# Schedule rework of a hybrid GLA/MoBA macaron layer: longer lead over the late norm, regrouped down projections, a reordered first mixed-product unit, and a new scratch for the squares

A Trainium2 kernel in Tile, reviewed for correctness before it was run.

## The reference

~~~python
import jax
import jax.numpy as jnp
from jax import lax
import numpy as np
D_MODEL = 2048
BATCH = 1
SEQ = 256
DEPTH = 1
D_FF = 5632
GLA_HEADS = 4
GLA_DK = 128
GLA_DV = 256
GLA_CHUNK = 64
GLA_GATE_RANK = 16
GLA_GATE_NORMALIZER = 16.0
MOBA_HEADS = 8
MOBA_HEAD_DIM = 128
MOBA_BLOCK = 256
MOBA_TOPK = 3
MOBA_QUERY_CHUNK = 16
ALIBI_MAX_BIAS = 8.0
NORM_EPS = 1e-6
GLA_QK_WIDTH = GLA_HEADS * GLA_DK
GLA_V_WIDTH = GLA_HEADS * GLA_DV
MOBA_WIDTH = MOBA_HEADS * MOBA_HEAD_DIM
MIX_WIDTH = GLA_V_WIDTH + MOBA_WIDTH
IN_SIZES = (GLA_QK_WIDTH, GLA_QK_WIDTH, GLA_V_WIDTH, GLA_V_WIDTH, GLA_GATE_RANK, MOBA_WIDTH, MOBA_WIDTH, MOBA_WIDTH)
IN_WIDTH = 2 * GLA_QK_WIDTH + 2 * GLA_V_WIDTH + GLA_GATE_RANK + 3 * MOBA_WIDTH
kernel_name = "hybrid_gla_moba_macaron_layer"
def rms_norm(x, w):
    xf = x.astype(jnp.float32)
    y = xf * lax.rsqrt(jnp.mean(xf * xf, axis=-1, keepdims=True) + NORM_EPS)
    return (y * w.astype(jnp.float32)).astype(x.dtype)
def swiglu(h, w_gate, w_up, w_down):
    return (jax.nn.silu(h @ w_gate) * (h @ w_up)) @ w_down
def alibi_slopes(n_heads):
    return jnp.exp2(-ALIBI_MAX_BIAS * jnp.arange(1, n_heads + 1, dtype=jnp.float32) / n_heads)
def gla_mixer(q, k, v, log_a, g, norm_w):
    B, S, H, dk = q.shape
    dv = v.shape[-1]
    C = GLA_CHUNK
    N = S // C
    def to_chunks(t):
        return t.reshape(B, N, C, H, t.shape[-1]).transpose(1, 0, 3, 2, 4)
    qc = to_chunks(q * (dk ** -0.5))
    kc = to_chunks(k)
    vc = to_chunks(v)
    Gc = jnp.cumsum(to_chunks(log_a.astype(jnp.float32)), axis=3)
    causal = jnp.tril(jnp.ones((C, C), dtype=bool))
    def step(state, inp):
        qn, kn, vn, Gn = inp
        inter = jnp.einsum('bhcd,bhde->bhce', qn * jnp.exp(Gn), state)
        diff = Gn[:, :, :, None, :] - Gn[:, :, None, :, :]
        decay = jnp.exp(jnp.where(causal[:, :, None], diff, -jnp.inf))
        scores = jnp.einsum('bhid,bhjd,bhijd->bhij', qn, kn, decay)
        intra = jnp.einsum('bhij,bhje->bhie', scores, vn)
        G_last = Gn[:, :, -1:, :]
        new_state = (jnp.exp(G_last[:, :, 0, :])[..., None] * state
                     + jnp.einsum('bhcd,bhce->bhde', kn * jnp.exp(G_last - Gn), vn))
        return new_state, inter + intra
    state0 = jnp.zeros((B, H, dk, dv), jnp.float32)
    _, o = lax.scan(step, state0, (qc, kc, vc, Gc))
    o = o.transpose(1, 0, 3, 2, 4).reshape(B, S, H, dv).astype(v.dtype)
    o = rms_norm(o, norm_w)
    return (o * jax.nn.silu(g)).reshape(B, S, H * dv)
def moba_mixer(q, k, v):
    B, S, H, hd = q.shape
    BS = MOBA_BLOCK
    QC = MOBA_QUERY_CHUNK
    NB = -(-S // BS)
    SP = NB * BS
    q = q.transpose(0, 2, 1, 3)
    k = k.transpose(0, 2, 1, 3)
    v = v.transpose(0, 2, 1, 3)
    pad = ((0, 0), (0, 0), (0, SP - S), (0, 0))
    kb = jnp.pad(k, pad).reshape(B, H, NB, BS, hd)
    vb = jnp.pad(v, pad).reshape(B, H, NB, BS, hd)
    qblk = jnp.arange(S) // BS
    kmean = jnp.mean(kb, axis=3)
    gate = jnp.einsum('bhsd,bhnd->bhsn', q, kmean).astype(jnp.float32)
    past = jnp.arange(NB)[None, :] < qblk[:, None]
    gate = jnp.where(past, gate, -jnp.inf)
    n_sel = min(MOBA_TOPK, NB)
    _, sel_idx = lax.top_k(gate, n_sel)
    sel_valid = sel_idx < qblk[:, None]
    slopes = alibi_slopes(H)
    scale = hd ** -0.5
    bi = jnp.arange(B)[:, None, None, None]
    hi = jnp.arange(H)[None, :, None, None]
    offs = jnp.arange(BS)
    def attend(c):
        start = c * QC
        q_c = lax.dynamic_slice_in_dim(q, start, QC, axis=2)
        idx_c = lax.dynamic_slice_in_dim(sel_idx, start, QC, axis=2)
        val_c = lax.dynamic_slice_in_dim(sel_valid, start, QC, axis=2)
        t = start + jnp.arange(QC)
        own = start // BS
        k_sel = kb[bi, hi, idx_c]
        v_sel = vb[bi, hi, idx_c]
        s_sel = idx_c[..., None] * BS + offs
        dist_sel = (t[:, None, None] - s_sel).astype(jnp.float32)
        l_sel = (jnp.einsum('bhqd,bhqnkd->bhqnk', q_c, k_sel).astype(jnp.float32) * scale
                 - slopes[None, :, None, None, None] * dist_sel)
        l_sel = jnp.where(val_c[..., None], l_sel, -jnp.inf)
        k_own = lax.dynamic_index_in_dim(kb, own, axis=2, keepdims=False)
        v_own = lax.dynamic_index_in_dim(vb, own, axis=2, keepdims=False)
        dist_own = t[:, None] - (own * BS + offs)[None, :]
        l_own = (jnp.einsum('bhqd,bhkd->bhqk', q_c, k_own).astype(jnp.float32) * scale
                 - slopes[None, :, None, None] * dist_own.astype(jnp.float32))
        l_own = jnp.where(dist_own >= 0, l_own, -jnp.inf)
        logits = jnp.concatenate([l_sel.reshape(B, H, QC, n_sel * BS), l_own], axis=-1)
        p = jax.nn.softmax(logits, axis=-1).astype(v.dtype)
        p_sel = p[..., :n_sel * BS].reshape(B, H, QC, n_sel, BS)
        p_own = p[..., n_sel * BS:]
        return (jnp.einsum('bhqnk,bhqnkd->bhqd', p_sel, v_sel)
                + jnp.einsum('bhqk,bhkd->bhqd', p_own, v_own))
    o = lax.map(attend, jnp.arange(S // QC))
    return o.transpose(1, 0, 3, 2, 4).reshape(B, S, H * hd)
def hybrid_mixer(h, w_in, w_decay_up, b_decay, gla_norm_w, w_out):
    B, S, _ = h.shape
    proj = h @ w_in
    points = []
    acc = 0
    for size in IN_SIZES[:-1]:
        acc += size
        points.append(acc)
    gq, gk, gv, gg, glr, mq, mk, mv = jnp.split(proj, points, axis=-1)
    log_a = jax.nn.log_sigmoid(glr @ w_decay_up + b_decay) / GLA_GATE_NORMALIZER
    gh = lambda t: t.reshape(B, S, GLA_HEADS, -1)
    mh = lambda t: t.reshape(B, S, MOBA_HEADS, -1)
    o_gla = gla_mixer(gh(gq), gh(gk), gh(gv), gh(log_a), gh(gg), gla_norm_w)
    o_moba = moba_mixer(mh(mq), mh(mk), mh(mv))
    return jnp.concatenate([o_gla, o_moba], axis=-1) @ w_out
def setup_inputs(seed: int = 0) -> dict:
    key = jax.random.key(seed)
    ks = jax.random.split(key, 18)
    L = DEPTH
    def normal(k, shape, fan_in):
        return jax.random.normal(k, shape, jnp.float32) * (fan_in ** -0.5)
    def gain(k, shape):
        return 1.0 + 0.05 * jax.random.normal(k, shape, jnp.float32)
    return {
        "x": jax.random.normal(ks[0], (BATCH, SEQ, D_MODEL), jnp.float32),
        "ffn1_pre_norm": gain(ks[1], (L, D_MODEL)),
        "ffn1_w_gate": normal(ks[2], (L, D_MODEL, D_FF), D_MODEL),
        "ffn1_w_up": normal(ks[3], (L, D_MODEL, D_FF), D_MODEL),
        "ffn1_w_down": normal(ks[4], (L, D_FF, D_MODEL), D_FF),
        "ffn1_post_norm": gain(ks[5], (L, D_MODEL)),
        "mix_pre_norm": gain(ks[6], (L, D_MODEL)),
        "w_in": normal(ks[7], (L, D_MODEL, IN_WIDTH), D_MODEL),
        "gla_w_decay_up": normal(ks[8], (L, GLA_GATE_RANK, GLA_QK_WIDTH), GLA_GATE_RANK),
        "gla_b_decay": 0.05 * jax.random.normal(ks[9], (L, GLA_QK_WIDTH), jnp.float32),
        "gla_out_norm": gain(ks[10], (L, GLA_DV)),
        "w_out": normal(ks[11], (L, MIX_WIDTH, D_MODEL), MIX_WIDTH),
        "mix_post_norm": gain(ks[12], (L, D_MODEL)),
        "ffn2_pre_norm": gain(ks[13], (L, D_MODEL)),
        "ffn2_w_gate": normal(ks[14], (L, D_MODEL, D_FF), D_MODEL),
        "ffn2_w_up": normal(ks[15], (L, D_MODEL, D_FF), D_MODEL),
        "ffn2_w_down": normal(ks[16], (L, D_FF, D_MODEL), D_FF),
        "ffn2_post_norm": gain(ks[17], (L, D_MODEL)),
    }
def reference(x, ffn1_pre_norm, ffn1_w_gate, ffn1_w_up, ffn1_w_down, ffn1_post_norm,
              mix_pre_norm, w_in, gla_w_decay_up, gla_b_decay, gla_out_norm, w_out, mix_post_norm,
              ffn2_pre_norm, ffn2_w_gate, ffn2_w_up, ffn2_w_down, ffn2_post_norm):
    h = x
    for l in range(DEPTH):
        f1 = swiglu(rms_norm(h, ffn1_pre_norm[l]), ffn1_w_gate[l], ffn1_w_up[l], ffn1_w_down[l])
        h = h + 0.5 * rms_norm(f1, ffn1_post_norm[l])
        m = hybrid_mixer(rms_norm(h, mix_pre_norm[l]), w_in[l], gla_w_decay_up[l],
                         gla_b_decay[l], gla_out_norm[l], w_out[l])
        h = h + rms_norm(m, mix_post_norm[l])
        f2 = swiglu(rms_norm(h, ffn2_pre_norm[l]), ffn2_w_gate[l], ffn2_w_up[l], ffn2_w_down[l])
        h = h + 0.5 * rms_norm(f2, ffn2_post_norm[l])
    return h
_drawn_inputs = setup_inputs
def setup_inputs(seed=0):
    import zlib
    import numpy as np
    out = dict(_drawn_inputs(seed))
    spreads = {}
    factors = {'gla_b_decay': 4.357, 'ffn2_post_norm': 3.577}
    for name, (base, spread) in spreads.items():
        noise = np.random.default_rng([zlib.crc32(name.encode()), seed]).standard_normal(out[name].shape)
        drawn = base * np.exp(spread * noise) if base else spread * noise
        out[name] = jnp.asarray(drawn.astype(out[name].dtype))
    for name, factor in factors.items():
        out[name] = (out[name] * factor).astype(out[name].dtype)
    return out
~~~

## The kernel before

This version passed the check below.

~~~python
from collections import deque
from contextlib import ExitStack
import numpy as np
import concourse.bass as bass
import concourse.tile as tile
from concourse import mybir
from concourse._compat import with_exitstack
F32 = mybir.dt.float32
F32R = mybir.dt.float32r
AF = mybir.ActivationFunctionType
ALU = mybir.AluOpType
AX = mybir.AxisListType
PSUM = bass.MemoryType.PSUM
P = 128
D = 2048
KT = D // P
S = 256
NT = S // P
FF = 5632
NB = FF // 512
EPS = 1e-6
HG, DK, DV = 4, 128, 256
HM, HD = 8, 128
CH = 64
RANK = 16
GATE_NORM = 16.0
LEVELS = (1, 2, 4, 8, 16, 32, 64)
NL = len(LEVELS) + 1
NEG = -1.0e30
RAW = 5
RING = 8
NQ = 2
LEAD = 4
IZ = 5
DOWN_FFN = ((0, 8), (8, 16), (16, 24), (24, 32), (32, 42), (42, 44))
DOWN_MIX = ((0, 14), (14, 16))
FFN = [("up", 0, ()), ("up", 1, ()), ("up", 2, ())]
for _g in range(4):
    for _i, _ms in enumerate(((0, 1), (2, 3))):
        FFN += [("down", _g, _ms), ("up", 3 + 2 * _g + _i, ())]
FFN += [("down", 4, range(4)), ("down", 5, range(4))]
UNIT = [("q", 0), ("s", 4), ("s", 12), ("s", 5), ("s", 13), ("q", 1), ("s", 6), ("s", 14), ("s", 7), ("s", 15)]
@with_exitstack
def layer(ctx, tc, xT, x, wn, wpo, cst, msk, bdec, wup, wglr, gu1, dn1, win, wo, gu2, dn2, out):
    nc = tc.nc
    V, A, T, SY = nc.vector, nc.scalar, nc.tensor, nc.sync
    const = ctx.enter_context(tc.tile_pool(name="const", bufs=1))
    ring = ctx.enter_context(tc.tile_pool(name="ring", bufs=1))
    big = ctx.enter_context(tc.tile_pool(name="big", bufs=1))
    small = ctx.enter_context(tc.tile_pool(name="small", bufs=2))
    ps = ctx.enter_context(tc.tile_pool(name="ps", bufs=4, space=PSUM))
    source, forms = [], []
    def plan(src):
        forms.append(("w", len(source)))
        source.append(src)
    def plan_quad(w11, w12, w22, w21):
        forms.extend((kind, len(source)) for kind in ("w11", "t1", "t3", "w22", "t2", "w21", "t4"))
        source.extend((w11, w12, w22, w21))
    def plan_down(w, g, ms):
        n = w.shape[0] // 4
        a, b = g
        for m in ms:
            for i in range(a // 2, b // 2):
                plan(w[m * n + i])
    def plan_up(gu, b):
        gu = gu[b * 16:b * 16 + 16]
        if b == 0:
            for i in range(16):
                plan(gu[i])
            return
        for kind, i in UNIT:
            if kind == "q":
                plan_quad(gu[i], gu[8 + i], gu[8 + NQ + i], gu[NQ + i])
            else:
                plan(gu[i])
    def plan_ffn(gu, dn):
        for kind, i, ms in FFN:
            if kind == "up":
                plan_up(gu, i)
            else:
                plan_down(dn, DOWN_FFN[i], ms)
    plan_ffn(gu1, dn1)
    for i in range(96):
        plan(win[i])
    for g in DOWN_MIX:
        plan_down(wo, g, range(4))
    plan_ffn(gu2, dn2)
    raws, ready, sums = [], [], []
    read, used, freed = [0], [0], [0]
    sum_pool = [None]
    def load(cuts=1):
        i = len(raws)
        n = source[i].shape[-1]
        raw = ring.tile([P, 1024], F32, name="raw", bufs=RAW)
        w = n // cuts
        for c in range(0, n, w):
            SY.dma_start(raw[:, c:c + w], source[i][:, c:c + w])
        raws.append(raw)
    def split(w, cuts=1):
        hi = ring.tile([P, 1024], F32R, name="whi", bufs=RING)
        lo = ring.tile([P, 1024], F32R, name="wlo", bufs=RING)
        n = 1024 // cuts
        for c in range(0, 1024, n):
            c = slice(c, c + n)
            A.activation(hi[:, c], w[:, c], AF.Copy)
            V.tensor_tensor(lo[:, c], w[:, c], hi[:, c].bitcast(F32), ALU.subtract)
        ready.append((hi, lo))
    def added(name, a, b):
        t = sum_pool[0].tile([P, 1024], F32, name=name, tag="sum", bufs=2)
        V.tensor_tensor(t, a, b, ALU.add)
        sums.append(t)
    NEEDS = {"w": 1, "w11": 2, "t1": 3, "t3": 3, "w22": 3, "t2": 3, "w21": 4, "t4": 4}
    ENDS = {"w": 1, "w11": 1, "t1": 1, "t3": 2, "w22": 3, "t2": 3, "w21": 4, "t4": 4}
    def can_prep():
        i = len(ready)
        if i >= len(forms) or i - freed[0] >= RING:
            return False
        kind, r = forms[i]
        return len(raws) >= r + NEEDS[kind] and (kind[0] != "t" and kind != "w11" or sum_pool[0] is not None)
    def prep(cuts=1):
        kind, r = forms[len(ready)]
        w = raws[r:r + 4]
        if kind == "w" or kind == "w11":
            if kind == "w11":
                added("t1", w[0], w[1])
            split(w[0], cuts)
        elif kind == "t1":
            added("t2", sums[-1], w[2])
            split(sums[-2])
        elif kind == "t3":
            added("t3", w[1], w[2])
            split(sums[-1])
        elif kind == "w22":
            split(w[2])
        elif kind == "t2":
            split(sums[-2])
        elif kind == "w21":
            V.tensor_tensor(sums[-2], sums[-2], w[3], ALU.add)
            split(w[3])
        else:
            split(sums[-2])
        read[0] = r + ENDS[kind]
    def ahead():
        more = True
        while more:
            more = False
            while len(raws) < min(len(source), read[0] + RAW):
                load()
            if can_prep():
                prep()
                more = True
    def take():
        i = used[0]
        used[0] += 1
        ahead()
        got, ready[i] = ready[i], None
        return got
    def done():
        freed[0] += 1
        ahead()
    side = deque()
    def step():
        while side:
            try:
                return next(side[0])
            except StopIteration:
                side.popleft()
    def idle(n):
        for _ in range(n):
            yield
    def flush():
        while side:
            step()
    def warm(x):
        A.activation(small.tile([P, 1], F32, name="warm"), x, AF.Sqrt)
    eps = const.tile([P, 1], F32, name="eps")
    V.memset(eps, EPS)
    warm(eps)
    wns = const.tile([P, 50], F32, name="wns")
    SY.dma_start(wns, wn)
    wpre = [wns[:, i * KT:(i + 1) * KT] for i in range(3)]
    wgla = wns[:, 48:50]
    h = big.tile([P, NT, D], F32, name="h")
    xh = big.tile([P, KT, 2 * S], F32R, name="xh")
    f = big.tile([P, 4, NT, 512], F32, name="f")
    cs = const.tile([P, 256], F32, name="cs")
    ident, ones = cs[:, 0:128], cs[:, 128:256]
    def post_weight(wpost, i, scale, half):
        n = D // 2
        SY.dma_start(wpost, bass.AP(tensor=wpo.tensor, offset=wpo.offset + i * D + half * n, ap=[[0, P], [1, n]]))
        if scale != 1.0:
            A.activation(wpost, wpost, AF.Copy, scale=scale)
    def pt():
        return ps.tile([P, 2, 512], F32, name="pt")
    def refined(root, v):
        w = root.shape[-1]
        t = lambda name: small.tile([P, w], F32, name=name + str(w), bufs=4)
        r0, a, rc = t("rs_r"), t("rs_a"), t("rs_c")
        V.reciprocal(r0, root)
        V.tensor_tensor(a, r0, r0, ALU.mult)
        V.tensor_tensor(a, a, v, ALU.mult)
        V.scalar_tensor_tensor(rc, a, 1.5, r0, op0=ALU.add, op1=ALU.mult)
        return rc
    def rstd_tok(parts, n):
        t = lambda name: small.tile([P, 1], F32, name=name, bufs=4)
        ss, s, v = t("rt_q"), t("rt_s"), t("rt_v")
        V.tensor_reduce(ss, parts, AX.X, ALU.add)
        A.activation(s, ss, AF.Sqrt, bias=eps, scale=1.0 / n)
        V.tensor_scalar(v, ss, -0.5 / n, -0.5 * EPS, op0=ALU.mult, op1=ALU.add)
        return refined(s, v)
    def row_of(cols):
        p = pt()
        row = p[:, 0, 0:len(cols) * P]
        for j, c in enumerate(cols):
            T.matmul(row[:, j * P:(j + 1) * P], c.to_broadcast([P, P]), ident, start=True, stop=True)
        return row
    def rstd(groups, n):
        w = len(groups) * NT
        p = pt()
        col = p[:, 0, 0:w]
        for j in range(w):
            parts = groups[j // NT]
            c = slice(j % NT * P, (j % NT + 1) * P)
            for i, q in enumerate(parts):
                T.matmul(p[:, 0, j:j + 1], q[:, c], ones[:, 0:1], start=i == 0, stop=i == len(parts) - 1)
        s = small.tile([P, w], F32, name="rs_s")
        v = small.tile([P, w], F32, name="rs_v")
        A.activation(s, col, AF.Sqrt, bias=eps, scale=1.0 / n)
        V.tensor_scalar(v, col, -0.5 / n, -0.5 * EPS, op0=ALU.mult, op1=ALU.add)
        rc = refined(s, v)
        return row_of([rc[:, j:j + 1] for j in range(w)])
    def rb(r, n):
        return r[:, None, :].to_broadcast([P, n, S])
    def mm4(p2, hi, lo, k0, first, last):
        hv, lv = (x.rearrange("p (k c) -> p k c", k=2) for x in (hi, lo))
        for k in range(2):
            a = xh[:, k0 + k, :]
            for j in range(4):
                o = p2[j // 2][:, j % 2]
                c = slice(j * P, (j + 1) * P)
                T.matmul(o, hv[:, k, c], a, start=first and k == 0, stop=False)
                T.matmul(o[:, S:], lv[:, k, c], a[:, 0:S], start=False, stop=last and k == 1)
    def xrhs(k):
        return xh[:, k, :]
    def mmt(o, t, slot, ks, first, last, lhs):
        hv, lv = (x.rearrange("p (k c) -> p k c", k=2) for x in slot)
        for i, k in enumerate(ks):
            a = lhs(k)
            hi, lo = a[:, t * P:(t + 1) * P], a[:, S + t * P:S + (t + 1) * P]
            T.matmul(o, hi, hv[:, i], start=first and i == 0, stop=False)
            T.matmul(o, hi, lv[:, i], start=False, stop=False)
            T.matmul(o, lo, hv[:, i], start=False, stop=last and i == 1)
    def total(dst, p, tmp):
        b = tmp.tile([P, 2, S], F32, name="tb")
        A.activation(b, p[:, :, S:], AF.Copy)
        V.tensor_tensor(dst, p[:, :, 0:S], b, ALU.add)
    def columns(p, late=None):
        n0 = 0
        if late is not None:
            lead = []
            for t in range(NT):
                late.chunk(t, 0)
                late.chunk(t, 1)
                for i in range(LEAD):
                    if t == 0:
                        lead.append(take())
                    mmt(p[:, t], t, lead[i], (2 * i, 2 * i + 1), i == 0, False, xrhs)
                    if t == 0 and i == 1:
                        late.update(1)
                    if t == 1:
                        done()
            for t in range(NT):
                late.chunk(t, 2)
                late.chunk(t, 3)
            n0 = LEAD
        for i in range(n0, 8):
            slot = take()
            for t in range(NT):
                mmt(p[:, t], t, slot, (2 * i, 2 * i + 1), i == 0, i == 7, xrhs)
            done()
            step()
    ss = [small.tile([P, 4], F32, name="ss%d" % t) for t in range(NT)]
    def down(g, ms, lhs):
        a, b = g
        n = (b - a) // 2
        for m in ms:
            p = pt()
            for i in range(n):
                slot = take()
                for t in range(NT):
                    mmt(p[:, t], t, slot, (a + 2 * i, a + 2 * i + 1), i == 0, i == n - 1, lhs)
                done()
                step()
            if a == 0:
                A.activation(f[:, m], p, AF.Copy)
            else:
                V.tensor_tensor(f[:, m], f[:, m], p, ALU.add)
    def down_last(g, lhs, wpost, fin):
        a, b = g
        n = (b - a) // 2
        warm(eps)
        slots = []
        for t in range(NT):
            for m in range(4):
                p = pt()[:, t]
                for i in range(n):
                    if t == 0:
                        slots.append(take())
                    mmt(p, t, slots[m * n + i], (a + 2 * i, a + 2 * i + 1), i == 0, i == n - 1, lhs)
                    if t == 1:
                        done()
                d = f[:, m, t]
                V.tensor_tensor(d, d, p, ALU.add)
                A.activation(p, d, AF.Square, accum_out=ss[t][:, m:m + 1])
                V.tensor_tensor(d, d, wpost[m // 2][:, m % 2], ALU.mult)
            fin(t, ss[t])
    class Late:
        def __init__(self, w):
            self.w = w
            self.hs = [small.tile([P, 4], F32, name="hs%d" % t) for t in range(NT)]
            self.rc = [None] * NT
            self.r = {}
            self.p = {}
            self.rr = None
        def after(self, t, ss):
            self.r[t] = rstd_tok(ss, D)
            if t == 0:
                self.update(0)
        def update(self, t):
            for m in range(4):
                c = h[:, t, m * 512:(m + 1) * 512]
                V.scalar_tensor_tensor(c, f[:, m, t], self.r[t], c, op0=ALU.mult, op1=ALU.add)
                A.activation(f[:, m, t], c, AF.Square, accum_out=self.hs[t][:, m:m + 1])
            self.rc[t] = rstd_tok(self.hs[t], D)
        def chunk(self, t, c):
            if c % 2 == 0:
                self.p[t] = pt()
            p = self.p[t][:, c % 2]
            for j in range(4):
                k = 4 * c + j
                T.transpose(p[:, j * P:(j + 1) * P], h[:, t, k * P:(k + 1) * P], ident)
            for j in range(4):
                k, w = 4 * c + j, self.w[:, 4 * c + j:4 * c + j + 1]
                self.split(k, t * P, P, p[:, j * P:(j + 1) * P], w)
        def split(self, k, c0, n, src, w):
            hi, lo = xh[:, k, c0:c0 + n], xh[:, k, S + c0:S + c0 + n]
            A.activation(hi, src, AF.Copy, scale=w)
            V.scalar_tensor_tensor(lo, src, w, hi.bitcast(F32), op0=ALU.mult, op1=ALU.subtract)
        def row(self):
            if self.rr is None:
                self.rr = small.tile([P, S], F32, name="rr")
                A.activation(self.rr, row_of(self.rc), AF.Copy)
            return self.rr
    def ffn(late, first, post, scale, fin):
        with ExitStack() as es:
            fp = es.enter_context(tc.tile_pool(name="ffn", bufs=1))
            sum_pool[0] = fp
            acts = {}
            rho = small.tile([P, 1], F32, name="rho")
            mix = fp.tile([P, 2, 4, 2 * NQ, P], F32R, name="mix", tag="mix")
            def mixed():
                while None in late.rc:
                    yield
                V.reciprocal(rho, late.rc[0])
                V.tensor_tensor(rho, rho, late.rc[1], ALU.mult)
                row = small.tile([P, P], F32, name="rrow", bufs=1)
                A.activation(row, row_of([rho]), AF.Copy)
                yield
                v = f.rearrange("p m t c -> p (m t c)").rearrange("p (k s) -> p k s", s=S)
                for k in range(0, 4 * NQ, 4):
                    c = v[:, k:k + 4]
                    V.tensor_tensor(c, xh[:, k:k + 4, 0:S].bitcast(F32), xh[:, k:k + 4, S:].bitcast(F32), ALU.add)
                    yield
                    V.tensor_tensor(c[:, :, P:], c[:, :, P:], row[:, None, :].to_broadcast([P, 4, P]), ALU.mult)
                    yield
                k0, k1 = slice(0, 2 * NQ), slice(2 * NQ, 4 * NQ)
                x11, x12, x21, x22 = v[:, k0, 0:P], v[:, k1, 0:P], v[:, k0, P:], v[:, k1, P:]
                m = v[:, 4 * NQ:8 * NQ].rearrange("p k s -> p (k s)").rearrange("p (n k s) -> p n k s", n=4, s=P)
                V.tensor_tensor(m[:, 0], x22, x21, ALU.subtract)
                V.scalar_tensor_tensor(m[:, 1], m[:, 0], -1.0, x11, op0=ALU.mult, op1=ALU.subtract)
                yield
                V.tensor_tensor(m[:, 2], x11, x21, ALU.subtract)
                V.tensor_tensor(m[:, 3], x12, m[:, 1], ALU.add)
                for i in range(0, 4, 2):
                    yield
                    A.activation(mix[:, 0, i:i + 2], m[:, i:i + 2], AF.Copy)
                    V.tensor_tensor(mix[:, 1, i:i + 2], m[:, i:i + 2], mix[:, 0, i:i + 2].bitcast(F32), ALU.subtract)
            def mlhs(i):
                return lambda k: mix[:, :, i, k]
            def xlhs(half, t):
                return lambda k: xh[:, 2 * NQ * half + k].rearrange("p (a s) -> p a s", a=2)[:, :, t * P:(t + 1) * P]
            def product(o, slot, q, lhs, first, last):
                hv, lv = (x.rearrange("p (k c) -> p k c", k=2) for x in slot)
                for i in range(2):
                    a = lhs(2 * q + i)
                    T.matmul(o, a[:, 0], hv[:, i], start=first and i == 0, stop=False)
                    T.matmul(o, a[:, 0], lv[:, i], start=False, stop=False)
                    T.matmul(o, a[:, 1], hv[:, i], start=False, stop=last and i == 1)
            def unit(b):
                p16, p57, p23, q4e = pt(), pt(), pt(), pt()
                into = {"w11": (p16[:, 0], xlhs(0, 0)), "t1": (p57[:, 0], mlhs(0)), "t3": (p57[:, 1], mlhs(2)),
                        "t2": (p16[:, 1], mlhs(1)), "w22": (p23[:, 1], mlhs(3)), "w21": (p23[:, 0], xlhs(1, 0)),
                        "t4": (q4e[:, 0], xlhs(1, 1))}
                s = fp.tile([P, NT, 512], F32, name="fs", bufs=2)
                u = fp.tile([P, NT, 512], F32, name="fu")
                nq, ns = 0, 0
                for kind, i in UNIT:
                    if kind == "q":
                        nq += 1
                        for _ in range(7):
                            name = forms[used[0]][0]
                            o, lhs = into[name]
                            alone = name in ("w11", "t1", "t3", "t2")
                            product(o, take(), i, lhs, nq == 1, alone and nq == NQ)
                            done()
                        if nq == NQ:
                            A.activation(s[:, 0], p16[:, 0], AF.Copy)
                            V.tensor_tensor(s[:, 1], p16[:, 1], s[:, 0], ALU.add)
                            V.tensor_tensor(u[:, 0], p57[:, 0], s[:, 1], ALU.add)
                            V.tensor_tensor(s[:, 1], p57[:, 1], s[:, 1], ALU.add)
                            V.tensor_tensor(u[:, 1], p57[:, 1], u[:, 0], ALU.add)
                    else:
                        ns += 1
                        slot = take()
                        j, k = i // 8, 2 * (i % 8)
                        end = ns > 2 * (8 - 2 * NQ) - 2
                        mmt(p23[:, j], 0, slot, (k, k + 1), False, end, xrhs)
                        mmt(q4e[:, j], 1, slot, (k, k + 1), j == 1 and ns == 2, end, xrhs)
                        done()
                        if nq == NQ:
                            step()
                V.tensor_tensor(s[:, 0], p23[:, 0], s[:, 0], ALU.add)
                V.tensor_tensor(u[:, 0], p23[:, 1], u[:, 0], ALU.subtract)
                V.scalar_tensor_tensor(s[:, 1], q4e[:, 0], rho, s[:, 1], op0=ALU.mult, op1=ALU.add)
                V.scalar_tensor_tensor(u[:, 1], q4e[:, 1], rho, u[:, 1], op0=ALU.mult, op1=ALU.subtract)
                A.activation(s, s, AF.Silu, scale=late.rc[0])
                V.scalar_tensor_tensor(s, u, late.rc[0], s, op0=ALU.mult, op1=ALU.mult)
                side.append(turned(b, s))
            def up(b):
                g2 = pt()
                columns(g2, late if b == 0 and not first else None)
                while None in late.rc:
                    step()
                s = fp.tile([P, NT, 512], F32, name="fs", bufs=2)
                for t in range(NT):
                    A.activation(s[:, t], g2[:, t], AF.Silu, scale=late.rc[t])
                u2 = pt()
                side.append(mixed())
                columns(u2)
                for t in range(NT):
                    V.scalar_tensor_tensor(s[:, t], u2[:, t], late.rc[t], s[:, t], op0=ALU.mult, op1=ALU.mult)
                flush()
                side.append(turned(b, s))
            def turned(b, s):
                yield
                p = pt()
                for j in range(4):
                    for t in range(NT):
                        T.transpose(p[:, j // 2, j % 2 * S + t * P:j % 2 * S + (t + 1) * P],
                                    s[:, t, j * P:(j + 1) * P], ident)
                src = p.rearrange("p a (j s) -> p (a j) s", s=S)
                a = fp.tile([P, 4, 2 * S], F32R, name="act", bufs=3)
                A.activation(a[:, :, 0:S], src, AF.Copy)
                V.tensor_tensor(a[:, :, S:], src, a[:, :, 0:S].bitcast(F32), ALU.subtract)
                acts[b] = a
                yield
            def arhs(k):
                return acts[k // 4][:, k % 4, :]
            for kind, i, ms in FFN:
                if kind == "down" and i < 5:
                    down(DOWN_FFN[i], ms, arhs)
                elif kind == "down":
                    down_last(DOWN_FFN[i], arhs, wpost, fin)
                else:
                    (up if i == 0 else unit)(i)
                if kind == "up" and i == 10:
                    both = fp.tile([P, 2, 4, 2 * NQ, P], F32, name="wpost", tag="mix")
                    both = both.rearrange("p a b c s -> p (a b c s)")
                    wpost = [both[:, h * 1024:h * 1024 + 1024].rearrange("p (m c) -> p m c", m=2) for h in range(2)]
                    for i in range(2):
                        post_weight(wpost[i], post, scale, i)
            sum_pool[0] = None
    def write_out(t, ss):
        r = rstd_tok(ss, D)
        for m in range(4):
            c = h[:, t, m * 512:(m + 1) * 512]
            V.scalar_tensor_tensor(c, f[:, m, t], r, c, op0=ALU.mult, op1=ALU.add)
            (SY if m % 2 == 0 else A).dma_start(out[t * P:(t + 1) * P, m * 512:(m + 1) * 512], c)
    late = Late(wpre[0])
    with tc.tile_pool(name="first", bufs=1) as first:
        hT = first.tile([P, KT, S], F32, name="hT")
        for k in range(0, KT, 2):
            SY.dma_start(hT[:, k:k + 2, :], xT[:, k:k + 2, :])
            if k in (0, 2, 4, 6, 10):
                load(2 if k == 0 else 1)
                prep(2 if k == 0 else 1)
        SY.dma_start(cs, cst[:, 0:256])
        for k in range(KT):
            late.split(k, 0, S, hT[:, k], late.w[:, k:k + 1])
    def first_norm():
        for t in range(NT):
            SY.dma_start(h[:, t], x[t * P:(t + 1) * P, :])
            yield
        for t in range(NT):
            for m in range(4):
                A.activation(f[:, m, t], h[:, t, m * 512:(m + 1) * 512], AF.Square, accum_out=late.hs[t][:, m:m + 1])
            late.rc[t] = rstd_tok(late.hs[t], D)
            yield
    side.append(first_norm())
    mixer_in = Late(wpre[1])
    ffn(late, True, 0, 0.5, mixer_in.after)
    with ExitStack() as es:
        mp = es.enter_context(tc.tile_pool(name="mix", bufs=1))
        tmp = es.enter_context(tc.tile_pool(name="mixt", bufs=2))
        late = mixer_in
        cm = mp.tile([P, 512], F32, name="cm")
        ms = mp.tile([P, NL, P], F32, name="ms")
        bd = mp.tile([P, HG * DK], F32, name="bd")
        wu = mp.tile([2 * RANK, HG * DK], F32, name="wu")
        gr = mp.tile([P, KT, RANK], F32, name="gr")
        gw = mp.tile([P, KT, 2 * RANK], F32R, name="gw")
        cum, bias = cm[:, 0:128], cm[:, 128:512]
        SY.dma_start(gr.rearrange("p k c -> p (k c)"), wglr)
        SY.dma_start(bd, bass.AP(tensor=bdec.tensor, offset=bdec.offset, ap=[[0, P], [1, HG * DK]]))
        SY.dma_start(wu, wup)
        SY.dma_start(cm, cst[:, 256:768])
        SY.dma_start(ms, msk)
        def quad(name):
            return mp.tile([P, 4, S], F32, name=name, tag="quad", bufs=4)
        def lvl(name):
            return mp.tile([P, HG, S], F32, name=name, tag="lv", bufs=3)
        def long(name):
            return mp.tile([P, HG, S], F32, name=name, tag="long", bufs=1)
        def flat(x, b):
            return x.rearrange("p h s -> p (h s)").rearrange("p (n b) -> p n b", b=b)
        def block_t(name, scale, act=None, every=None):
            p2 = (pt(), pt())
            for hc in range(8):
                hi, lo = take()
                mm4(p2, hi, lo, 2 * hc, hc == 0, hc == 7)
                done()
                step()
                if every is not None:
                    every(hc)
            q = quad(name)
            ts = [tmp.tile([P, 2, S], F32, name="bt") for _ in range(2)]
            for t, p in zip(ts, p2):
                total(t, p, tmp)
            side.append(scaled(q, ts, scale, act))
            return q
        def scaled(q, ts, scale, act):
            for j, t in enumerate(ts):
                d = q[:, 2 * j:2 * j + 2, :]
                V.scalar_tensor_tensor(d, t, scale, rb(late.row(), 2), op0=ALU.mult, op1=ALU.mult)
                if act is not None:
                    A.activation(d, d, act)
            yield
        def block_v(n, late_=None):
            p = pt()
            columns(p, late_)
            v = f[:, n]
            for t in range(NT):
                A.activation(v[:, t], p[:, t], AF.Copy, scale=late.rc[t])
            return v
        gv = [block_v(0, late), block_v(1)]
        gq = block_t("gq", DK ** -0.5)
        p = pt()[:, 0]
        A.activation(gw[:, :, 0:RANK], gr, AF.Copy)
        V.tensor_tensor(gw[:, :, RANK:], gr, gw[:, :, 0:RANK].bitcast(F32), ALU.subtract)
        for k in range(KT):
            T.matmul(p[:2 * RANK], gw[:, k], xh[:, k, :], start=k == 0, stop=k == KT - 1)
        gl = mp.tile([2 * RANK, S], F32, name="gl")
        A.activation(gl, p[:2 * RANK, S:], AF.Copy)
        V.tensor_tensor(gl, p[:2 * RANK, 0:S], gl, ALU.add)
        G = long("G")
        def tok(x):
            return x.rearrange("p h s -> p (h s)").rearrange("p (t c) -> p t c", t=NT)
        def decays():
            V.tensor_tensor(gl, gl, late.row()[:2 * RANK], ALU.mult)
            yield
            pz = pt()
            for t in range(NT):
                T.matmul(pz[:, t], gl[:, t * P:(t + 1) * P], wu, start=True, stop=True)
            z, e = tok(lvl("z")), tok(lvl("e"))
            V.tensor_tensor(z, pz, bd[:, None, :].to_broadcast([P, NT, HG * DK]), ALU.add)
            A.activation(e, z, AF.Abs)
            A.activation(e, e, AF.Exp, scale=-1.0)
            A.activation(e, e, AF.Ln, bias=1.0)
            V.scalar_tensor_tensor(z, z, 0.0, e, op0=ALU.min, op1=ALU.subtract)
            yield from idle(IZ)
            pg = pt().rearrange("p a b -> p (a b)").rearrange("p (h s) -> p h s", h=HG)
            for hd in range(HG):
                for t in range(NT):
                    T.matmul(pg[:, hd, t * P:(t + 1) * P], z[:, t, hd * DK:(hd + 1) * DK], cum, start=True, stop=True)
            A.activation(G, pg, AF.Copy)
        side.append(decays())
        gk = block_t("gk", 1.0)
        st = [mp.tile([P, HG, P], F32, name="st%d" % i) for i in range(3)]
        def decayed(s, dd):
            A.activation(dd, dd, AF.Exp)
            for half, src in enumerate((gk, gq)):
                c = slice(half * s, (half + 1) * s)
                V.tensor_tensor(flat(dd, 2 * s)[:, :, c], flat(src, 2 * s)[:, :, c], flat(dd, 2 * s)[:, :, c], ALU.mult)
            return dd
        def own():
            p = pt()
            pv = p.rearrange("p t (h c) -> p t h c", h=HG)
            for t in range(NT):
                c = slice(t * P, (t + 1) * P)
                for hd in range(HG):
                    T.matmul(pv[:, t, hd], gk[:, hd, c], gq[:, hd, c], start=True, stop=True)
            for t in range(NT):
                V.tensor_tensor(st[t], pv[:, t], ident[:, None, :].to_broadcast([P, HG, P]), ALU.mult)
        def level(s):
            dd = lvl("dd")
            gb, db = flat(G, 2 * s), flat(dd, 2 * s)
            ref = gb[:, :, s - 1:s].to_broadcast([P, HG * S // (2 * s), s])
            if s < CH:
                V.tensor_tensor(db[:, :, s:], gb[:, :, s:], ref, ALU.subtract)
            else:
                V.tensor_copy(db[:, :, s:], gb[:, :, s:])
            V.tensor_tensor(db[:, :, :s], ref, gb[:, :, :s], ALU.subtract)
            return decayed(s, dd)
        def level_scores(i, s, m):
            p = pt()
            half = P // 2
            for t in range(NT):
                c = slice(t * P, (t + 1) * P)
                for hd in range(HG):
                    q = m[:, hd, c].rearrange("p (n b) -> p n b", b=2 * s)[:, :, s:]
                    T.matmul(p[:, t, hd * half:(hd + 1) * half], m[:, hd, c], q, start=True, stop=True)
            mk = ms[:, i, :].bitcast(mybir.dt.int32).rearrange("p (n b) -> p n b", b=2 * s)[:, :, s:]
            n = P // (2 * s)
            for t in range(NT):
                V.copy_predicated(st[t].rearrange("p h (n b) -> p h n b", b=2 * s)[:, :, :, s:],
                                  mk[:, None].to_broadcast([P, HG, n, s]),
                                  p[:, t, 0:HG * half].rearrange("p (h n b) -> p h n b", h=HG, b=s))
        def cross():
            dd = lvl("dd")
            c = [slice(i * CH, (i + 1) * CH) for i in range(4)]
            def last(i):
                return G[:, :, (i + 1) * CH - 1:(i + 1) * CH].to_broadcast([P, HG, CH])
            V.tensor_tensor(dd[:, :, c[0]], last(0), G[:, :, c[0]], ALU.subtract)
            V.tensor_tensor(dd[:, :, c[0]], dd[:, :, c[0]], last(1), ALU.add)
            V.tensor_tensor(dd[:, :, c[1]], last(1), G[:, :, c[1]], ALU.subtract)
            V.tensor_copy(dd[:, :, c[2]], G[:, :, c[2]])
            V.tensor_tensor(dd[:, :, c[3]], G[:, :, c[3]], last(2), ALU.add)
            return decayed(P, dd)
        def cross_scores(m):
            p = pt()[:, 0].rearrange("p (h c) -> p h c", h=HG)
            for hd in range(HG):
                T.matmul(p[:, hd], m[:, hd, 0:P], m[:, hd, P:S], start=True, stop=True)
            A.activation(st[2], p, AF.Copy)
        def gla_scores():
            m = level(LEVELS[0])
            yield from idle(2)
            own()
            for i, s in enumerate(LEVELS):
                m2 = level(LEVELS[i + 1]) if i + 1 < len(LEVELS) else cross()
                level_scores(i, s, m)
                m = m2
                yield from idle(2)
            cross_scores(m)
        def gla_out(j):
            p = pt()
            for a in range(2):
                for e_ in range(2):
                    c = slice(a * DV + e_ * P, a * DV + (e_ + 1) * P)
                    o = p[:, a, e_ * S:(e_ + 1) * S]
                    hd = 2 * j + a
                    T.matmul(o[:, 0:P], gv[j][:, 0, c], st[0][:, hd], start=True, stop=True)
                    T.matmul(o[:, P:S], gv[j][:, 0, c], st[2][:, hd], start=True, stop=False)
                    T.matmul(o[:, P:S], gv[j][:, 1, c], st[1][:, hd], start=False, stop=True)
            go.append(lvl("go"))
            o = go[j]
            A.activation(o, p.rearrange("p a (e s) -> p (a e) s", e=2), AF.Copy)
            yield from idle(2)
            sq = []
            for a in range(2):
                sq.append(tmp.tile([P, 2, S], F32, name="sqo", tag="bt"))
                A.activation(sq[a], o[:, 2 * a:2 * a + 2], AF.Square)
            row = rstd([[x[:, 0], x[:, 1]] for x in sq], DV)
            for i in range(4):
                V.scalar_tensor_tensor(o[:, i], o[:, i], wgla[:, i % 2:i % 2 + 1],
                                       row[:, i // 2 * S:(i // 2 + 1) * S], op0=ALU.mult, op1=ALU.mult)
            yield
        def moba_scores(q, k, h0, lgs):
            p = pt()
            lg = tmp.tile([P, 2, 384], F32, name="lg")
            lgs.append(lg)
            for a in range(2):
                T.matmul(p[:, a, 0:128], q[:, h0 % 4 + a, 0:P], k[:, h0 % 4 + a, 0:P], start=True, stop=True)
                T.matmul(p[:, a, 128:384], q[:, h0 % 4 + a, P:S], k[:, h0 % 4 + a, 0:S], start=True, stop=True)
                V.scalar_tensor_tensor(lg[:, a], bias, 2.0 ** -(h0 + a + 1), p[:, a, 0:384], op0=ALU.mult, op1=ALU.add)
            yield from idle(2)
            sm = tmp.tile([P, 2, 2, 2], F32, name="sm")
            qs = (slice(0, 128), slice(128, 384))
            for t in range(NT):
                V.tensor_reduce(sm[:, 0, t, :], lg[:, :, qs[t]], AX.X, ALU.max, negate=True)
            for a in range(2):
                for t in range(NT):
                    A.activation(lg[:, a, qs[t]], lg[:, a, qs[t]], AF.Exp, bias=sm[:, 0, t, a:a + 1],
                                 accum_out=sm[:, 1, t, a:a + 1])
            V.reciprocal(sm[:, 1], sm[:, 1])
            for a in range(2):
                for t in range(NT):
                    V.tensor_scalar(lg[:, a, qs[t]], lg[:, a, qs[t]], sm[:, 1, t, a:a + 1], None, op0=ALU.mult)
            yield from idle(2)
        def moba_out(lgs, i, v, o, h0):
            lg = lgs[i]
            p = pt()
            for a in range(2):
                for j in range(3):
                    T.transpose(p[:, a, j * P:(j + 1) * P], lg[:, a, j * P:(j + 1) * P], ident)
            w = tmp.tile([P, 2, 384], F32, name="pw", bufs=1)
            A.activation(w, p[:, :, 0:384], AF.Copy)
            yield from idle(2)
            p = pt()
            for a in range(2):
                c = slice((h0 % 4 + a) * HD, (h0 % 4 + a + 1) * HD)
                T.matmul(p[:, a, 0:S], v[:, 0, c], w[:, a, 0:S], start=True, stop=False)
                T.matmul(p[:, a, P:S], v[:, 1, c], w[:, a, S:384], start=False, stop=True)
            A.activation(o[:, h0 % 4:h0 % 4 + 2, :], p[:, :, 0:S], AF.Copy)
            yield from idle(2)
        side.append(gla_scores())
        go, mo = [], []
        for j in range(2):
            side.append(gla_out(j))
        for half in range(2):
            h0 = 4 * half
            mq = block_t("mq", HD ** -0.5)
            mk = block_t("mk", 1.0)
            lgs = []
            for i in range(2):
                side.append(moba_scores(mq, mk, h0 + 2 * i, lgs))
            mv = block_v(2 + half)
            mo.append(lvl("mo") if half == 0 else long("mo"))
            for i in range(2):
                side.append(moba_out(lgs, i, mv, mo[half], h0 + 2 * i))
        def whole(kt, src):
            A.activation(xh[:, kt, 0:S], src, AF.Copy)
            V.tensor_tensor(xh[:, kt, S:], src, xh[:, kt, 0:S].bitcast(F32), ALU.subtract)
        def moba_rows(hc):
            if hc >= 4:
                for kt in (2 * hc - 8, 2 * hc - 7):
                    whole(kt, mo[kt // 4][:, kt % 4])
        g = block_t("g", 1.0, AF.Silu)
        flush()
        V.tensor_tensor(go[0], go[0], g, ALU.mult)
        g = block_t("g", 1.0, AF.Silu, moba_rows)
        flush()
        V.tensor_tensor(go[1], go[1], g, ALU.mult)
        for i in range(8):
            whole(8 + i, go[i // 4][:, i % 4])
        wpost = [quad("wpost%d" % i).rearrange("p (m j) s -> p m (j s)", m=2) for i in range(2)]
        for i in range(2):
            post_weight(wpost[i], 1, 1.0, i)
        ffn2_in = Late(wpre[2])
        down(DOWN_MIX[0], range(4), xrhs)
        down_last(DOWN_MIX[1], xrhs, wpost, ffn2_in.after)
    ffn(ffn2_in, False, 2, 0.5, write_out)
def _halves(w, cols):
    k, n = w.shape
    return w.reshape(k // 256, 2, P, n // cols, cols).transpose(3, 0, 2, 1, 4)
def _constants():
    i = np.arange(P)
    c = np.zeros((P, 768), np.float32)
    c[:, 0:128] = np.eye(P)
    c[:, 128:256] = 1.0
    same = (i[:, None] // CH) == (i[None, :] // CH)
    c[:, 256:384] = np.where((i[:, None] <= i[None, :]) & same, 1.0 / GATE_NORM, 0.0)
    c[:, 384:512] = np.where(i[None, :] <= i[:, None], i[None, :] - i[:, None], NEG)
    c[:, 512:640] = i[None, :] - i[:, None] - P
    c[:, 640:768] = c[:, 384:512]
    m = np.zeros((P, NL, P), np.float32)
    for n, s in enumerate(LEVELS):
        j, q = i[:, None], i[None, :]
        m[:, n] = (j // (2 * s) == q // (2 * s)) & (j % (2 * s) < s) & (q % (2 * s) >= s)
    m[:, NL - 1] = np.eye(P)
    return c, m
def _lay_out(x, ffn1_pre_norm, ffn1_w_gate, ffn1_w_up, ffn1_w_down, ffn1_post_norm, mix_pre_norm, w_in,
             gla_w_decay_up, gla_b_decay, gla_out_norm, w_out, mix_post_norm, ffn2_pre_norm, ffn2_w_gate,
             ffn2_w_up, ffn2_w_down, ffn2_post_norm):
    a = {}
    a["xT"] = x[0].T.reshape(KT, P, S).transpose(1, 0, 2)
    a["x"] = x[0]
    col = lambda w: w.reshape(-1, P).T
    a["wn"] = np.concatenate([col(w[0]) for w in (ffn1_pre_norm, mix_pre_norm, ffn2_pre_norm, gla_out_norm)], axis=1)
    a["wpo"] = np.concatenate([ffn1_post_norm, mix_post_norm, ffn2_post_norm])
    a["cst"], a["msk"] = _constants()
    a["bdec"] = gla_b_decay[0]
    a["wup"] = np.concatenate([gla_w_decay_up[0], gla_w_decay_up[0]])
    for n, (g, u, d) in (("1", (ffn1_w_gate, ffn1_w_up, ffn1_w_down)), ("2", (ffn2_w_gate, ffn2_w_up, ffn2_w_down))):
        a["gu" + n] = np.stack([_halves(g[0], 512), _halves(u[0], 512)], axis=1).reshape(-1, P, 1024)
        a["dn" + n] = _halves(d[0], 512).reshape(-1, P, 1024)
    w = w_in[0]
    o = np.cumsum([0, HG * DK, HG * DK, HG * DV, HG * DV, RANK, HM * HD, HM * HD, HM * HD])
    a["wglr"] = w[:, o[4]:o[5]].reshape(KT, P, RANK).transpose(1, 0, 2).reshape(P, KT * RANK)
    starts = [o[2], o[2] + 512, o[0], o[1], o[5], o[6], o[7], o[5] + 512, o[6] + 512, o[7] + 512, o[3], o[3] + 512]
    a["win"] = np.concatenate([_halves(w[:, s:s + 512], 512).reshape(-1, P, 1024) for s in starts])
    a["wo"] = _halves(np.concatenate([w_out[0][1024:], w_out[0][:1024]]), 512).reshape(-1, P, 1024)
    return {k: np.ascontiguousarray(v) for k, v in a.items()}
_ORDER = ["xT", "x", "wn", "wpo", "cst", "msk", "bdec", "wup", "wglr", "gu1", "dn1", "win", "wo", "gu2", "dn2"]
def kernel(**inputs):
    import concourse.bacc as bacc
    from concourse.bass_utils import run_bass_kernel_spmd
    arrays = _lay_out(**{k: np.asarray(v) for k, v in inputs.items()})
    nc = bacc.Bacc("TRN2", target_bir_lowering=False, num_devices=1, dynamic_dma_scratch_size=1024)
    args = [nc.dram_tensor("in_" + n, arrays[n].shape, mybir.dt.from_np(arrays[n].dtype), kind="ExternalInput").ap()
            for n in _ORDER]
    args.append(nc.dram_tensor("out_0", (S, D), F32, kind="ExternalOutput").ap())
    with tile.TileContext(nc) as tc:
        layer(tc, *args)
    r = run_bass_kernel_spmd(nc, [{"in_" + n: arrays[n] for n in _ORDER}], core_ids=[0])
    return np.ascontiguousarray(r.results[0]["out_0"])[None]
~~~

## The change

The change aims to remove stalls where one sub-layer hands over to the next. The first projection after a norm now runs all eight weight slots for token tile 0 before token tile 1, with the remaining transposes woven into the loop. The last group of each down projection grows to two slots per column block, so more matmul work covers the closing statistics. Unit 1 of each FFN starts with its plain products, so that the mixed operands have time to arrive. The squares go to SBUF instead of back into PSUM, and the activation transposes are issued a few steps later.

~~~diff
--- before.py
+++ after.py
@@ -29,17 +29,18 @@
 NEG = -1.0e30
 RAW = 5
 RING = 8
 NQ = 2
-LEAD = 4
+LEAD = 8
 IZ = 5
-DOWN_FFN = ((0, 8), (8, 16), (16, 24), (24, 32), (32, 42), (42, 44))
-DOWN_MIX = ((0, 14), (14, 16))
+DOWN_FFN = ((0, 8), (8, 16), (16, 24), (24, 32), (32, 40), (40, 44))
+DOWN_MIX = ((0, 12), (12, 16))
 FFN = [("up", 0, ()), ("up", 1, ()), ("up", 2, ())]
 for _g in range(4):
     for _i, _ms in enumerate(((0, 1), (2, 3))):
         FFN += [("down", _g, _ms), ("up", 3 + 2 * _g + _i, ())]
 FFN += [("down", 4, range(4)), ("down", 5, range(4))]
+UNIT1 = [("s", 4), ("s", 12), ("s", 5), ("s", 13), ("s", 6), ("s", 14), ("q", 0), ("q", 1), ("s", 7), ("s", 15)]
 UNIT = [("q", 0), ("s", 4), ("s", 12), ("s", 5), ("s", 13), ("q", 1), ("s", 6), ("s", 14), ("s", 7), ("s", 15)]
 @with_exitstack
 def layer(ctx, tc, xT, x, wn, wpo, cst, msk, bdec, wup, wglr, gu1, dn1, win, wo, gu2, dn2, out):
     nc = tc.nc
@@ -67,9 +68,9 @@
         if b == 0:
             for i in range(16):
                 plan(gu[i])
             return
-        for kind, i in UNIT:
+        for kind, i in UNIT1 if b == 1 else UNIT:
             if kind == "q":
                 plan_quad(gu[i], gu[8 + i], gu[8 + NQ + i], gu[NQ + i])
             else:
                 plan(gu[i])
@@ -263,16 +264,15 @@
                 late.chunk(t, 1)
                 for i in range(LEAD):
                     if t == 0:
                         lead.append(take())
-                    mmt(p[:, t], t, lead[i], (2 * i, 2 * i + 1), i == 0, False, xrhs)
-                    if t == 0 and i == 1:
+                    mmt(p[:, t], t, lead[i], (2 * i, 2 * i + 1), i == 0, i == 7, xrhs)
+                    if i in (0, 2):
+                        late.chunk(t, 2 + i // 2)
+                    if t == 0 and i == 2:
                         late.update(1)
                     if t == 1:
                         done()
-            for t in range(NT):
-                late.chunk(t, 2)
-                late.chunk(t, 3)
             n0 = LEAD
         for i in range(n0, 8):
             slot = take()
             for t in range(NT):
@@ -294,9 +294,9 @@
             if a == 0:
                 A.activation(f[:, m], p, AF.Copy)
             else:
                 V.tensor_tensor(f[:, m], f[:, m], p, ALU.add)
-    def down_last(g, lhs, wpost, fin):
+    def down_last(g, lhs, wpost, sq, fin):
         a, b = g
         n = (b - a) // 2
         warm(eps)
         slots = []
@@ -310,9 +310,9 @@
                     if t == 1:
                         done()
                 d = f[:, m, t]
                 V.tensor_tensor(d, d, p, ALU.add)
-                A.activation(p, d, AF.Square, accum_out=ss[t][:, m:m + 1])
+                A.activation(sq, d, AF.Square, accum_out=ss[t][:, m:m + 1])
                 V.tensor_tensor(d, d, wpost[m // 2][:, m % 2], ALU.mult)
             fin(t, ss[t])
     class Late:
         def __init__(self, w):
@@ -403,16 +403,21 @@
                         "t4": (q4e[:, 0], xlhs(1, 1))}
                 s = fp.tile([P, NT, 512], F32, name="fs", bufs=2)
                 u = fp.tile([P, NT, 512], F32, name="fu")
                 nq, ns = 0, 0
-                for kind, i in UNIT:
+                begun = set()
+                def first(name):
+                    new = name not in begun
+                    begun.add(name)
+                    return new
+                for kind, i in UNIT1 if b == 1 else UNIT:
                     if kind == "q":
                         nq += 1
                         for _ in range(7):
                             name = forms[used[0]][0]
                             o, lhs = into[name]
                             alone = name in ("w11", "t1", "t3", "t2")
-                            product(o, take(), i, lhs, nq == 1, alone and nq == NQ)
+                            product(o, take(), i, lhs, first(name), alone and nq == NQ)
                             done()
                         if nq == NQ:
                             A.activation(s[:, 0], p16[:, 0], AF.Copy)
                             V.tensor_tensor(s[:, 1], p16[:, 1], s[:, 0], ALU.add)
@@ -423,10 +428,10 @@
                         ns += 1
                         slot = take()
                         j, k = i // 8, 2 * (i % 8)
                         end = ns > 2 * (8 - 2 * NQ) - 2
-                        mmt(p23[:, j], 0, slot, (k, k + 1), False, end, xrhs)
-                        mmt(q4e[:, j], 1, slot, (k, k + 1), j == 1 and ns == 2, end, xrhs)
+                        mmt(p23[:, j], 0, slot, (k, k + 1), first(("w21", "w22")[j]), end, xrhs)
+                        mmt(q4e[:, j], 1, slot, (k, k + 1), first(("t4", "e")[j]), end, xrhs)
                         done()
                         if nq == NQ:
                             step()
                 V.tensor_tensor(s[:, 0], p23[:, 0], s[:, 0], ALU.add)
@@ -451,9 +456,9 @@
                     V.scalar_tensor_tensor(s[:, t], u2[:, t], late.rc[t], s[:, t], op0=ALU.mult, op1=ALU.mult)
                 flush()
                 side.append(turned(b, s))
             def turned(b, s):
-                yield
+                yield from idle(3 if b else 1)
                 p = pt()
                 for j in range(4):
                     for t in range(NT):
                         T.transpose(p[:, j // 2, j % 2 * S + t * P:j % 2 * S + (t + 1) * P],
@@ -469,9 +474,9 @@
             for kind, i, ms in FFN:
                 if kind == "down" and i < 5:
                     down(DOWN_FFN[i], ms, arhs)
                 elif kind == "down":
-                    down_last(DOWN_FFN[i], arhs, wpost, fin)
+                    down_last(DOWN_FFN[i], arhs, wpost, fp.tile([P, NT, 512], F32, name="fu")[:, 0], fin)
                 else:
                     (up if i == 0 else unit)(i)
                 if kind == "up" and i == 10:
                     both = fp.tile([P, 2, 4, 2 * NQ, P], F32, name="wpost", tag="mix")
@@ -756,9 +761,10 @@
         for i in range(2):
             post_weight(wpost[i], 1, 1.0, i)
         ffn2_in = Late(wpre[2])
         down(DOWN_MIX[0], range(4), xrhs)
-        down_last(DOWN_MIX[1], xrhs, wpost, ffn2_in.after)
+        sq = tmp.tile([P, 2, S], F32, name="tb").rearrange("p a s -> p (a s)")
+        down_last(DOWN_MIX[1], xrhs, wpost, sq, ffn2_in.after)
     ffn(ffn2_in, False, 2, 0.5, write_out)
 def _halves(w, cols):
     k, n = w.shape
     return w.reshape(k // 256, 2, P, n // cols, cols).transpose(3, 0, 2, 1, 4)
~~~

## The check

The check is the build for the chip, then a run in the instruction-level simulator with its race detector on. The run must end, and the outputs must be finite and agree with the reference within bounds. The ways it can end:

A. it passes
B. a data race: two accesses to the same memory (SBUF, PSUM or DRAM) that nothing orders, a PSUM bank conflict among them
C. a semaphore race: a wait that different increments can meet, or an increment or clear that is not ordered with a wait and can change what the wait sees
D. deadlock or hang: instructions wait on each other for ever, whether the build finds the cycle, the simulator stops, or the run times out
E. NaN or inf turns up in an output or on the way
F. wrong values: finite, but they differ from the reference by more than the check allows
G. a read of memory that was never written or still holds another tile's data, or an access out of bounds
H. the build refuses the kernel: no space, an operand or instruction that the hardware rules do not allow, or a check of the builder such as low-precision accumulation
I. the chip stops the program with an error

## The review, before the run

**Weight ring (`RING = 8`).** `columns` with `late` now takes eight slots before its first `done()`. `can_prep` stops at `i - freed[0] >= RING`, so indices freed..freed+7 may be prepared, which is exactly eight. Every earlier take has been paired with a `done()`, so the ring starts empty. `down_last` now holds 4 × 2 = 8 slots for both (40,44) and (12,16), which also just fits. The prep that reuses slot n is traced only after the `t == 1` matmul that last reads it. That matmul waits on chunks traced earlier, so no cycle forms.

**Late chunks.** Chunk 2 (k 8..11) is traced at `i == 0` and first read at i = 4. Chunk 3 (k 12..15) is traced at `i == 2` and first read at i = 6. `update(1)` runs at t = 0, i = 2, before `chunk(1, 0)` transposes `h[:, 1]`, and it fills `rc[1]` before use. `i == 7` now closes the group, and `range(8, 8)` adds nothing. The steps lost here ran on an empty `side` in both late callers.

**PSUM start flags in `unit`.** Each accumulator is one full 2 KiB bank. The Trainium skill's PSUM page says a starting matmul clears the written bits of its whole bank, so exactly one start per bank is needed.
- In `UNIT1`, s4 starts `p23[:, 0]` and `q4e[:, 0]`, and s12 starts `p23[:, 1]` and `q4e[:, 1]`. The keys "w21", "w22" and "t4" are shared with `into`, so the quads then accumulate.
- In `UNIT`, q0 starts the seven products and s12 starts "e", as before.
- `end` is true for ns = 7 and 8. These are s7 and s15, the last writers in both orders.
- The local `first` shadows nothing in `up`, because `unit` is a sibling scope.

**Plan against use.** `plan_up` and `unit` pick `UNIT1` by the same test `b == 1`, so the forms match the takes. Back-to-back quads on `sum` with two buffers are safe: t4's split reads t2 before the next `added("t1", ...)` is traced.

**Delayed `turned`.** This is the place that deserves the least trust, because a missed step would leave `acts` unset.
- Unit 1 gives two steps (s7, s15). `idle(1)` uses the first and the second writes `acts[0]`.
- Unit 2 gives four steps. The first pops `turned(0)` and starts `turned(1)`; three are idle, and the fourth writes `acts[1]`. That is exactly in time for `down` group 0.
- Later units get eight steps in each half of a `down` group, so step 4 suffices.
- `acts[10]` is written at step 4 of the sixteen in group (32,40), which reads only `acts[8]` and `acts[9]`. Its slot comes from `acts[7]`, already finished.
- `acts[3]` still waits for `acts[0]` (bufs=3) until m = 3 has read it, a wait the old version also had.

**Slots for `fs`, `fu` and PSUM.** Unit 2's `s` takes the slot freed when `turned(0)` ran in unit 1. `turned` needs a fifth PSUM tile, but p16 and p57 have been read after q1 by then. In `columns`, `p` and the chunk tiles rotate over four slots without a cycle.

**Square scratch.** `sq` reuses tag "fu" (same shape, last read in unit 10) or "tb" (512 fp32, bufs=2). It adds no SBUF and is written only by ScalarE. The tile is never read, as with `warm`. ScalarE's read of `d` is ordered by Tile before the multiply that overwrites it.

**Down groups.** FFN: 22 halves per column block, with i = 20, 21 last. Mixer: 8 halves, with 6, 7 last. `a == 0` still initialises `f[:, m]`. The ranges cover 0..44 and 0..16 once each.

**Numerics.** Only the order of fp32 additions changes. No operand or formula differs.

Chances: A 0.91, B 0.01, C 0.01, D 0.03, E 0.005, F 0.015, G 0.01, H 0.005, I 0.005.
Forecast: A.

## The result

The version passed the check. It also gave the right result on a Trainium2 chip.

## An earlier try

An earlier version of this change deadlocked:

~~~text
DeadlockException: Deadlock detected!
Tile wpost_5161 (needed by I-5162, InstDMACopy from kernel.py::191) is waiting for a slot of tag 'mix' of pool 'ffn' (bufs=1); all of that tag's slots are held by mix_169.
Tile fs_883 (needed by I-1126, InstActivation from kernel.py::422) is waiting for a slot of tag 'fs' (without tag= or offset=, a tile's tag is its name) of pool 'ffn' (bufs=2); all of that tag's slots are held by fs_379, fs_553.
Tile pt_1167 (needed by I-1168, InstMatmult from kernel.py::464) is waiting for a slot of tag 'pt' (without tag= or offset=, a tile's tag is its name) of pool 'ps' (bufs=4); all of that tag's slots are held by pt_879, pt_880, pt_881, pt_882.
Tile whi_1236 (needed by I-1238, InstActivation from kernel.py::106) is waiting for a slot of tag 'whi' (without tag= or offset=, a tile's tag is its name) of pool 'ring' (bufs=8); all of that tag's slots are held by whi_1084, whi_1096, whi_1108, whi_1120, whi_1143, whi_1161, whi_1191, whi_1209.
Tile t3_1284 (needed by I-1285, InstTensorTensor from kernel.py::111) is waiting for a slot of tag 'sum' of pool 'ffn' (bufs=2); all of that tag's slots are held by t1_1234, t2_1254.
[cut]
~~~

From that version to this one:

~~~diff
--- before.py
+++ after.py
@@ -457,7 +457,7 @@
                 flush()
                 side.append(turned(b, s))
             def turned(b, s):
-                yield from idle(3)
+                yield from idle(3 if b else 1)
                 p = pt()
                 for j in range(4):
                     for t in range(NT):
~~~

## Why

**Delay of `turned`.** An earlier try decides this one. It had `yield from idle(3)` for every unit, and the build refused it with a deadlock.

In code order, `up(0)` creates the first `fs` tile and unit 1 the second. Unit 1 calls `step()` only for s7 and s15, so with `idle(3)` both calls were spent inside the delay. Unit 2 then needs a third `fs` tile with `bufs=2`. Its first write is `A.activation(s[:, 0], p16[:, 0], AF.Copy)`, right after q1. The transposes of `turned(0)`, the last readers of the first `fs` tile, come only at unit 2's second `step()`, after that write in the code.

Those transposes need a fifth `pt` tile, and unit 2's p16, p57, p23 and q4e hold all four. None of them can go: p16 is read by the waiting activation, and the reads that free the other three depend on what that activation writes. So the activation waits for `turned(0)` to finish with the old `fs`, and `turned(0)` waits for a PSUM slot that the activation must free.

The message fits. `fs_883` waits on `fs_379` and `fs_553`, and `pt_1167` waits on `pt_879` to `pt_882`. A unit creates four `pt` tiles and then `fs`, which matches the consecutive numbers 879 to 883. The `whi`, `sum` and `wpost` waits read as work queued behind this cycle.

With `idle(3 if b else 1)`, s7 spends the one idle step and s15 traces the transposes inside unit 1. Unit 1's p16 and p57 were already read after q1, so a PSUM slot comes free. The first `fs` tile is released before unit 2 writes its own. `turned(1)` runs at unit 2's fourth step, before unit 3 needs its slot. The two versions differ only in this line.

**Start flags in `UNIT1`.** Plain products now open the banks of p23 and q4e, and the quads add to them. `first(name)` gives one start per accumulator in either order. Keeping the old `nq == 1` and `False` would have left s4 without a start and let q0 start the same banks later. By the PSUM page of the Trainium skill, that late start overwrites the partial sum with no error. Not run.

**Ring depth.** Both `LEAD = 8` and the last down groups (4 blocks × 2 slots) hold eight slots before the first `done()`, against `RING = 8`. A last group of three slots per block would need twelve. `can_prep` would then return false, and `ready[i]` in `take()` would have no entry. Not run.

**Late chunks.** `late.chunk(t, 2 + i // 2)` runs at i = 0 and i = 2, before the first reads of those rows at i = 4 and i = 6. `late.update(1)` comes before `chunk(1, 0)` in code order. Moved after it, chunk 0 of tile 1 would be transposed from the old `h`. Not run.

**Square scratch.** `sq` reuses an `fu` or `tb` slot, and nothing reads the squares. Only `accum_out` is used, as before.

**What is not settled.** No run isolates the ring, chunk, flag or scratch changes, so those rest on reading and on the whole passing. Whether the new schedule is faster is not shown.

## On a chip

The stated result says the version gave the right values on a Trainium2 chip, so for that run correctness is not left open. Nothing shown gives its time there. The PSUM page of the Trainium skill says written bits persist from one kernel to the next; by the code, every accumulation group opens with a start, so leftover bits should not matter.

## The review in hindsight

The forecast was right. The deciding step was counting `step()` calls: "Unit 1 gives two steps (s7, s15). `idle(1)` uses the first and the second writes `acts[0]`." Joined with "Unit 2's `s` takes the slot freed when `turned(0)` ran in unit 1" and "p16 and p57 have been read after q1 by then", it covers exactly the place where the earlier try deadlocked.

One real flaw is the reason given for distrusting `turned`: "a missed step would leave `acts` unset". The tighter limit was slots. With `idle(3)` everywhere, `turned(0)` would still have run in unit 2, and `acts[1]` would have been set after the second slot of `down` group 0, before its first read. The build stopped instead on `fs` with two slots and `pt` with four. The review held both halves of that cycle in one paragraph and the step count in another, but did not join them to say why `b == 0` needs the shorter delay.

A smaller one: "`p` and the chunk tiles rotate over four slots without a cycle" is stated without the count. The conclusion held.

## What to carry to other kernels

When a deferred step is delayed, count how many steps each trip really offers, and where the deferred reader of a tile is traced after the next tile of that tag must take its slot, check that this reader does not depend on the instruction that waits for the slot. Check both pools at once: the deferred work may itself need a slot that the waiting instruction holds, and that closes a cycle. When the order of accumulations into a PSUM bank changes and, as here, each accumulator has a bank to itself and is opened by a start, check that its first write carries the start flag and that no other start falls in the same bank while that sum is still open, since such a start can lose the partial sum on the chip without an error.
